# A change to a kernel

A Trainium2 kernel in raw Bass for eight cores. Each change is traced through the code before it is run; then its result is given, and at the end why.

## The inputs

From the reference program:

~~~python
D_MODEL = 1024
BATCH = 8
SEQ = 2048
DEPTH = 4
DEC_BATCH = 32
DEC_SEQ = 64
PAST_LEN = 1024
CHUNK = 64
HEAD_DIM = 64
N_HEADS = 8
KV_HEADS = 2
GROUP = N_HEADS // KV_HEADS
WINDOW = 128
WIN_CHUNKS = WINDOW // CHUNK
ATTN_WIDTH = N_HEADS * HEAD_DIM
KV_WIDTH = KV_HEADS * HEAD_DIM
CONV_DIM = 256
CONV_W = 3
MEM_HEADS = 4
MEM_WIDTH = MEM_HEADS * HEAD_DIM
N_MEM = 256
MIX_WIDTH = ATTN_WIDTH + CONV_DIM + MEM_WIDTH
SPLIT_IDX = [ATTN_WIDTH, ATTN_WIDTH + KV_WIDTH, ATTN_WIDTH + 2 * KV_WIDTH,
             ATTN_WIDTH + 2 * KV_WIDTH + CONV_DIM, ATTN_WIDTH + 2 * KV_WIDTH + 2 * CONV_DIM,
             ATTN_WIDTH + 2 * KV_WIDTH + 3 * CONV_DIM]
IN_WIDTH = ATTN_WIDTH + 2 * KV_WIDTH + 3 * CONV_DIM + MEM_WIDTH
D_FF = ((8 * D_MODEL // 3 + 255) // 256) * 256
EPS = 1e-6
ATTN_SCALE = HEAD_DIM ** -0.5
NEG = -1e30
kernel_name = "hymba_swa_sink_shortconv_memxattn_stream"
def setup_inputs(seed: int = 0) -> dict:
    key = jax.random.key(seed)
    ks = jax.random.split(key, 24)
    f32 = jnp.float32
    nrm = lambda k, shape, scale: jax.random.normal(k, shape, f32) * scale
    gain = lambda k, shape: 1.0 + 0.05 * jax.random.normal(k, shape, f32)
    win_rows = min(WINDOW, PAST_LEN)
    return {
        "x_prompt": nrm(ks[0], (BATCH, SEQ, D_MODEL), 1.0),
        "x_sample": nrm(ks[1], (DEC_BATCH, DEC_SEQ, D_MODEL), 1.0),
        "mem_prompt": nrm(ks[2], (BATCH, N_MEM, D_MODEL), 1.0),
        "cache_win_k": nrm(ks[3], (DEPTH, DEC_BATCH, win_rows, KV_HEADS, HEAD_DIM), 1.0),
        "cache_win_v": nrm(ks[4], (DEPTH, DEC_BATCH, win_rows, KV_HEADS, HEAD_DIM), 1.0),
        "cache_conv": nrm(ks[5], (DEPTH, DEC_BATCH, CONV_W - 1, CONV_DIM), 1.0),
        "cache_mem_k": nrm(ks[6], (DEPTH, DEC_BATCH, N_MEM, MEM_HEADS, HEAD_DIM), 1.0),
        "cache_mem_v": nrm(ks[7], (DEPTH, DEC_BATCH, N_MEM, MEM_HEADS, HEAD_DIM), 1.0),
        "attn_norm_g": gain(ks[8], (DEPTH, D_MODEL)),
        "w_in": nrm(ks[9], (DEPTH, D_MODEL, IN_WIDTH), D_MODEL ** -0.5),
        "q_norm_g": gain(ks[10], (DEPTH, HEAD_DIM)),
        "k_norm_g": gain(ks[11], (DEPTH, HEAD_DIM)),
        "sinks": nrm(ks[12], (DEPTH, N_HEADS), 0.5),
        "conv_w": nrm(ks[13], (DEPTH, CONV_W, CONV_DIM), CONV_W ** -0.5),
        "mem_norm_g": gain(ks[14], (DEPTH, D_MODEL)),
        "w_mem_kv": nrm(ks[15], (DEPTH, D_MODEL, 2 * MEM_WIDTH), D_MODEL ** -0.5),
        "mq_norm_g": gain(ks[16], (DEPTH, HEAD_DIM)),
        "mk_norm_g": gain(ks[17], (DEPTH, HEAD_DIM)),
        "out_norm_g": gain(ks[18], (DEPTH, MIX_WIDTH)),
        "w_out": nrm(ks[19], (DEPTH, MIX_WIDTH, D_MODEL), MIX_WIDTH ** -0.5),
        "ffn_norm_g": gain(ks[20], (DEPTH, D_MODEL)),
        "w_gate_up": nrm(ks[21], (DEPTH, D_MODEL, 2 * D_FF), D_MODEL ** -0.5),
        "w_down": nrm(ks[22], (DEPTH, D_FF, D_MODEL), D_FF ** -0.5),
    }
~~~

## The kernel

This version passes the check below. Parts that the changes do not touch are left out, as marked.

~~~python
import numpy as np
from contextlib import ExitStack
import concourse.bass as bass
import concourse.mybir as mybir
from concourse.bass_utils import run_bass_kernel_spmd
F32 = mybir.dt.float32
BF16 = mybir.dt.bfloat16
AF = mybir.ActivationFunctionType
ALU = mybir.AluOpType
DEPTH = 4
D = 1024
NCORES = 8
NG = 4
T = 576
TP = 512
H = 288
EPS = 1e-6
# ... lines 18 to 24 left out
XBUF = [[0, 1, 2, 3], [4, 5, 6, 7], [8, 9, 0, 1], [2, 3, 4, 5]]
ITEMS = ["w0", "m0", "w1", "w2", "w3", "ws", "m1", "ms"]
NI = len(ITEMS)
BEFORE = [next((t for t in range(s) if ORDER[t] == (ORDER[s][0] - 1, ORDER[s][1])), -1) for s in range(NS)]
MEMSTEP = {1: 1, 3: 2, 5: 3}
INPUTS = ["q0", "cc0", ".q0", "q1", "cx0", ".q1", "q2", "cc1", ".q2", "q3", "cx1", ".q3", "h", "k", "v", ".k", "m0", "cb0", ".m0", "m1", "cb1",
          ".m1"]
FILL = [28, 0, 28, 28, 28, 28, 28, 28, 48, 56]
XSQUARE = (3, 5)
# ... lines 34 to 39 stand in the diff
UPS = ((0, 1), (2, 3))
class Signal:
    def __init__(self, sem, by=1):
        self.sem, self.by, self.n, self.value = sem, by, 0, {}
    def mark(self, *key):
        self.n += self.by
        self.value[key] = self.n
        return self.sem, self.by
    def at(self, *key):
        return self.sem, self.value.get(key, 0)
class Waits:
    def __init__(self, e):
        self.e, self.seen = e, {}
    def wait_ge(self, sem, value):
        if self.e is not None and self.seen.get(sem.name, 0) < value:
            self.seen[sem.name] = value
            self.e.wait_ge(sem, value)
class Nothing:
    def then_inc(self, sem, by):
        return self
    def wait_ge(self, sem, value):
        return self
    def matmul(self, *a, **k):
        return self
    def activation(self, **k):
        return self
    def tensor_tensor(self, **k):
        return self
# ... lines 68 to 75 left out
    def dma_start(self, **k):
        return self
def halves(ap, n=H):
    return ap.rearrange("p (b n) -> p b n", b=2)[:, :, 0:n]
def build_program():
# ... lines 81 to 86 left out
    xT_in = din("xT", [NG, 4, 128, 2 * T])
# ... lines 88 to 118 left out
    with ExitStack() as es:
        def sb(name, shape, dt):
            return es.enter_context(nc.sbuf_tensor(name, shape, dt))
        def signal(name, by=1):
            return Signal(es.enter_context(nc.semaphore(name)), by)
        xp = [sb("x%d" % i, [128, 2, T], F32) for i in range(10)]
        xa = sb("xa", [128, 8, T], BF16)
# ... lines 126 to 128 left out
        kh = sb("kh", [128, T], BF16)
# ... lines 130 to 133 left out
        a_f = sb("a_f", [128, 4, T], F32)
# ... lines 135 to 137 left out
        sq = [sb("sq%d" % i, [128, 2, T], F32) for i in range(2)]
        sqs = [sb("sqs%d" % i, [128, T], BF16) for i in range(2)]
        sqh = sb("sqh0", [128, T], BF16)
        rs = [sb("rs%d" % i, [128, T], F32) for i in range(4)]
# ... lines 142 to 154 left out
        ones1024 = sb("ones1024", [128, 128], BF16)
# ... lines 156 to 159 left out
        mrstd = sb("mrstd", [128, 256], F32)
        act = sb("act", [128, NJ, T], BF16)
        xs = [xa[:].rearrange("p a t -> p (a t)").bitcast(F32)[:, 2 * T * i:2 * T * i + 2 * T].rearrange("p (a t) -> p a t", a=2)
              for i in range(2)]
        ps = [es.enter_context(nc.psum_tensor("ps%d" % i, [128, 1024], F32)) for i in range(4)]
        mm_in, mm_hn, mm_sc, mm_pv = signal("mm_in"), signal("mm_hn"), signal("mm_sc"), signal("mm_pv")
        mm_ns, mm_out, mm_up, mm_dn, mm_mem = signal("mm_ns"), signal("mm_out"), signal("mm_up"), signal("mm_dn"), signal("mm_mem")
        a_uq, a_sqh, a_ln, a_rs, a_v = signal("a_uq"), signal("a_sqh"), signal("a_ln"), signal("a_rs"), signal("a_v")
        a_sq, a_exp, a_dln, a_den, a_silu = signal("a_sq"), signal("a_exp"), signal("a_dln"), signal("a_den"), signal("a_silu")
        a_mem, a_sink, a_cb, a_lift = signal("a_mem"), signal("a_sink"), signal("a_cb"), signal("a_lift")
        v_set, v_uq, v_kf, v_kh, v_stg = signal("v_set"), signal("v_uq"), signal("v_kf"), signal("v_kh"), signal("v_stg")
        v_add, v_sqs, v_xa, v_mx, v_x = signal("v_add"), signal("v_sqs"), signal("v_xa"), signal("v_mx"), signal("v_x")
        v_act, v_pb, v_cb, v_den, v_at = signal("v_act"), signal("v_pb"), signal("v_cb"), signal("v_den"), signal("v_at")
# ... lines 173 to 178 stand in the diff
        st_g, st_p = [signal("st_g%d" % i, 16) for i in range(4)], [signal("st_p%d" % i, 16) for i in range(2)]
        st_y, st_m, st_d = [signal("st_y%d" % i, 16) for i in range(4)], [signal("st_m%d" % i, 16) for i in range(4)], signal("st_d", 16)
# ... lines 181 to 188 stand in the diff
            return gtab[:, l * GL + j: l * GL + j + n]
        def xc(g, c):
            return xp[XBUF[g][c // 2]][:, c % 2, :]
        def xpair(g, i):
            return xp[XBUF[g][i]]
        def mc(c):
            return xp[8 + c // 4][:, c // 2 % 2, 256 * (c % 2):256 * (c % 2) + 256]
        def mpair(i):
            return xp[8 + i // 2][:, i % 2, 0:512]
        def u2(u, n=H):
            return halves(ps[u][:], n)
# ... lines 200 to 238 left out
        def tensor_program(e):
            w = Waits(e)
            free = {}
            def tile(*key, k=8):
                n = place[key]
                width = WD.shape[-1] if key[0] == "dn" else 2048
                w.wait_ge(*ld_w[n % NW].at(n))
                return wb[n % NW][:, 0:width].rearrange("p (k n) -> p k n", k=k)
            def bank(u):
                for b in (u, (u, 0), (u, 1)):
                    if b in free:
                        for sem, value in free[b] if isinstance(free[b], list) else [free[b]]:
                            w.wait_ge(sem, value)
            def half_product(u, b, wv, co, src, si, chunk=None):
                for kc in range(8):
                    if chunk is not None:
                        w.wait_ge(*chunk(kc))
                    m = e.matmul(ps[u][:, 512 * b:512 * b + H], wv[:, kc, co:co + 128], src[:, kc, H * si:H * si + H], start=kc == 0,
                                 stop=kc == 7)
                return m
            def product(u, wv, co, src, sem, by, chunk=None):
                half_product(u, 0, wv, co, src, 0, chunk)
                half_product(u, 1, wv, co, src, 1).then_inc(sem, by)
            def sums(u, ones, src, sem, by, first=True, last=True):
                for si in range(2):
                    m = e.matmul(ps[u][:, 512 * si:512 * si + H], ones[:], src[:, H * si:H * si + H], start=first, stop=last)
                m.then_inc(sem, by)
            def inputs(s):
# ... lines 267 to 272 stand in the diff
                        if s:
                            w.wait_ge(*v_sqs.at(s - 1, "h"))
                            bank(u)
                            sums(u, ones1024, sqs[0], *mm_ns.mark(s - 1, "h"))
                            free[u] = a_ln.at(s - 1, "h")
                        continue
                    if name[0] == ".":
                        w.wait_ge(*a_sqh.at(s, name[1:]))
                        bank(u)
                        sums(u, bd64, sqh, *mm_hn.mark(s, name[1:]))
                        free[u] = a_ln.at(s, name[1:])
                        continue
# ... lines 285 to 290 stand in the diff
                            o = ps[u][:, 128 * tt:128 * tt + 128]
                            for kc in range(8):
                                m = e.matmul(o, xa[:, kc, t0:t0 + 128], wv[:, kc, 128:256], start=kc == 0, stop=kc == 7)
                        m.then_inc(*mm_in.mark(s, name))
                        free[u] = v_stg.at(s, "v")
                    else:
                        product(u, wv, co, xa, *mm_in.mark(s, name), chunk=(lambda kc: v_xa.at(s, kc)) if name == "q0" else None)
                        free[u] = {"q": a_uq, "m": a_uq, "k": v_kf, "cc": a_uq, "cx": v_pb, "cb": a_cb}[name.rstrip("0123")].at(s, name)
                    if s == 0 and name == "cx1":
                        memory(0, 1, 2)
            def memory(l, ua, ub):
                mn = memn(l)
                wv = tile("mem", l, 7)
                bank(ua)
                for c in range(2):
                    for kc in range(8):
                        w.wait_ge(*v_mem.at(l, "n", kc))
                        m = e.matmul(ps[ua][:, 512 * c:512 * c + 256], wv[:, kc, 128 * c:128 * c + 128], mn[kc], start=kc == 0, stop=kc == 7)
                    m.then_inc(*mm_mem.mark(l, "k%d" % c))
                free[ua] = a_mem.at(l, "k1")
                wv = tile("mem", l, 8)
                bank(ub)
                for kt in range(2):
# ... lines 314 to 316 left out
                    m.then_inc(*mm_mem.mark(l, "v%d" % kt))
                free[ub] = a_mem.at(l, "v1")
                bank(ua)
                for c in range(2):
                    w.wait_ge(*a_mem.at(l, "q%d" % c))
                    e.matmul(ps[ua][:, 512 * c:512 * c + 256], bd64[:], sqs[c][:, 0:256], start=True, stop=True).then_inc(
                        *mm_mem.mark(l, "s%d" % c))
                free[ua] = a_mem.at(l, "l1")
            def scores(s, k):
# ... lines 326 to 333 left out
                w.wait_ge(*v_car.at(BEFORE[s]))
# ... lines 335 to 348 left out
                elif item == "ws":
                    w.wait_ge(*ld_c["kcT"].at(s))
# ... lines 351 to 377 left out
            def values(s, k):
                g, l = ORDER[s]
                item = ITEMS[k]
                u = value_bank(s, k)
                bank(u)
                pp = pT[2 * (k % 2):2 * (k % 2) + 2]
                for h in range(2):
                    w.wait_ge(*(v_msk.at(s, k, h) if item in ("w0", "w1", "w2", "w3") else a_exp.at(s, k, h)))
                if item == "ws":
                    w.wait_ge(*ld_c["vc"].at(s))
                    for h in range(2):
                        for kd in range(2):
                            m = e.matmul(ps[u][:, 512 * h:512 * h + 256], vones(4 if kd else 9, h), pTs[h][:, 256 * kd:256 * kd + 256],
                                         start=kd == 0, stop=kd == 1)
                        m.then_inc(*mm_pv.mark(s, k, h))
                elif item == "ms":
                    for i in range(4):
                        w.wait_ge(*ld_mvc[i].at(s))
                    for h in range(2):
                        for c in range(2):
                            for kt in range(2):
                                m = e.matmul(ps[u][:, 512 * h + 64 * c:512 * h + 64 * c + 64], vones(26 + 2 * kt + c, h),
                                             pp[h][:, 0, 128 * c + 64 * kt:128 * c + 64 * kt + 64], start=kt == 0, stop=kt == 1)
                        m.then_inc(*mm_pv.mark(s, k, h))
                elif item[0] == "m":
                    c = int(item[1])
                    w.wait_ge(*v_mem.at(l, "v1"))
                    for h in range(2):
                        for kt in range(2):
                            m = e.matmul(ps[u][:, 512 * h:512 * h + 512], vones(10 + 4 * l + 2 * kt + c, h), pp[h][:, kt, :], start=kt == 0,
                                         stop=kt == 1)
                        m.then_inc(*mm_pv.mark(s, k, h))
                else:
                    p = int(item[1])
                    w.wait_ge(*a_v.at(s))
                    k0 = 0 if 4 * g + p > 0 else 1
                    for h in range(2):
                        for kd in range(k0, 2):
                            vi = p if kd else p - 1 if p else 5 + l
                            m = e.matmul(ps[u][:, 512 * h:512 * h + 512], vones(vi, h), pp[h][:, kd, :], start=kd == k0, stop=kd == 1)
                        m.then_inc(*mm_pv.mark(s, k, h))
                free[u] = [a_dln.at(s, k), v_lift.at(s, k)] if item[0] == "m" else [v_den.at(s, k), a_lift.at(s, k)]
            def down(s):
                free[0, 0] = free[0, 1] = free[0]
                for c in range(8):
                    for si in range(2):
                        for k in range(NJ):
                            if k % 11 == 0:
                                wv = tile("dn", s, c, k // 11, k=11)
# ... lines 427 to 437 left out
            def attention(s):
# ... lines 439 to 452 left out
                for k in range(NI):
# ... lines 454 to 459 left out
                    if k == NI - 2:
                        bank(1)
                        w.wait_ge(*v_sqs.at(s, "a0"))
                        sums(1, ones512, sqs[1], *mm_ns.mark(s, "a0"), last=False)
                        w.wait_ge(*v_sqs.at(s, "a1"))
                        sums(1, ones512, sqs[0], *mm_ns.mark(s, "a1"), first=False)
                        free[1] = a_ln.at(s, "a")
                w.wait_ge(*v_sqs.at(s, "mem"))
# ... lines 468 to 471 left out
            def outputs(s):
                for c in range(8):
                    u = TURN[c % 4]
                    wv = tile("out", s, c // 2)
# ... lines 476 to 483 left out
            def last_outputs():
                s = LAST
                for si in range(2):
                    for c in range(8):
                        b = (8 * si + c) % 7
                        wv = tile("out", s, c // 2)
                        bank((b // 2, b % 2))
                        half_product(b // 2, b % 2, wv, 128 * (c % 2), mx, si, (lambda kc: v_mx.at(s, *(("a", kc) if kc < 4 else (
                            "conv", 1) if kc < 6 else ("mem", kc - 6)))) if c + si == 0 else None).then_inc(*mm_out.mark(s, c, si))
# ... lines 493 to 495 left out
            def last_sums(si):
                w.wait_ge(*v_sqs.at(LAST, "h", si))
                bank((3, 1))
                e.matmul(ps[3][:, 512:512 + H], ones1024[:], sqs[0][:, H * si:H * si + H], start=True, stop=True).then_inc(
                    *mm_ns.mark(LAST, "h", si))
                free[3, 1] = a_ln.at(LAST, "h", si)
            def last_up():
                s = LAST
                for si in range(2):
                    if si:
                        last_sums(1)
                    for j in range(2):
                        wv = tile("up", s, j)
                        for half in range(2):
                            u = UPS[j][half]
                            bank((u, si))
                            m = half_product(u, si, wv, 128 * half, mx, si, (lambda kc: v_mx.at(s, "h", kc, si)) if j + half == 0 else None)
                            if si:
                                m.then_inc(*mm_up.mark(s, j, half))
# ... lines 515 to 526 stand in the diff
                    for half in range(2):
                        u = UPS[j % 2][half]
                        bank(u)
# ... lines 530 to 544 stand in the diff
                if s < LAST:
                    outputs(s)
                    inputs(s + 1)
                else:
                    last_outputs()
                    last_up()
                up(s)
            for _ in down(LAST):
                pass
        def scalar_program(e):
# ... lines 555 to 557 left out
            def ring(key, reader):
                i = turn[0] % 4
                turn[0] += 1
                rs_slot[key] = i
                if i in taken:
                    w.wait_ge(*taken[i])
                taken[i] = reader
                return rs[i]
            def rsqrt(u, key, reader):
                r = ring(key, reader)
                e.activation(out=halves(r[:]), in_=u2(u), func=AF.Ln, bias=EPS).then_inc(*a_ln.mark(*key))
                w.wait_ge(*a_ln.at(*key))
                e.activation(out=r[:], in_=r[:], func=AF.Exp, scale=-0.5).then_inc(*a_rs.mark(*key))
            def square(out, src, *key):
                e.activation(out=out, in_=src, func=AF.Square).then_inc(*a_sq.mark(*key))
            def head(s, name, before=None):
                c = {"q": 0, "m": 4, "c": 6}[name[0]] + int(name[-1])
                w.wait_ge(*mm_in.at(s, name))
                e.activation(out=halves(uq[:, c, :]), in_=u2(bank_of[name]), func=AF.Copy).then_inc(*a_uq.mark(s, name))
                if name[0] != "c":
                    if before is not None:
                        w.wait_ge(*mm_hn.at(s, before))
                    w.wait_ge(*a_uq.at(s, name))
                    e.activation(out=sqh[:], in_=uq[:, c, :], func=AF.Square).then_inc(*a_sqh.mark(s, name))
            def head_norm(s, name):
                w.wait_ge(*mm_hn.at(s, name))
                rsqrt(bank_of["." + name], (s, name), v_stg.at(s, "k") if name == "k" else v_uq.at(s, name))
            def inputs(s):
                sums = [name[1:] for name in INPUTS if name[0] == "."]
                for n, name in enumerate(INPUTS):
                    if name == "h":
                        if s:
                            w.wait_ge(*mm_ns.at(s - 1, "h"))
                            rsqrt(bank_of["h"], (s - 1, "h"), v_mx.at(s - 1, "h", 7))
                    elif name[0] == ".":
                        head_norm(s, name[1:])
                    elif name == "k":
                        w.wait_ge(*v_kf.at(s, "k"))
                        w.wait_ge(*mm_hn.at(s, sums[sums.index("k") - 1]))
                        e.activation(out=sqh[:], in_=kf[:], func=AF.Square).then_inc(*a_sqh.mark(s, "k"))
                    elif name == "v":
                        u = bank_of["v"]
                        w.wait_ge(*mm_in.at(s, "v"))
                        if s:
                            w.wait_ge(*v_car.at(s - 1))
                        e.activation(out=vtok[:, 0:4], in_=ps[u][:, 0:512].rearrange("p (t h n) -> p t h n", t=4, h=2), func=AF.Copy)
                        e.activation(out=vtok[64:128, 4], in_=ps[u][64:128, 512:640].rearrange("p (t n) -> p t n", t=2),
                                     func=AF.Copy).then_inc(*a_v.mark(s))
                    elif name in ("cb0", "cb1"):
                        w.wait_ge(*mm_in.at(s, name))
                        e.activation(out=halves(a_f[:, int(name[2]), :]), in_=u2(bank_of[name]), func=AF.Copy).then_inc(*a_cb.mark(s, name))
                    elif name not in ("cx0", "cx1"):
# ... lines 610 to 615 stand in the diff
                    if name == "cx1" and s == 0:
                        memory(0, 1, 2)
            def memory(l, ua, ub):
                for c in range(2):
                    w.wait_ge(*mm_mem.at(l, "k%d" % c))
                    if l:
                        w.wait_ge(*v_at.at(2 * l - 1, NI - 1))
                    e.activation(out=mst[c], in_=ps[ua][:, 512 * c:512 * c + 256], func=AF.Copy).then_inc(*a_mem.mark(l, "k%d" % c))
                for c in range(2):
                    w.wait_ge(*a_mem.at(l, "k%d" % c))
                    w.wait_ge(*mm_ns.at(2 * l if l else 0, "x1"))
                    e.activation(out=sqs[c][:, 0:256], in_=mst[c], func=AF.Square).then_inc(*a_mem.mark(l, "q%d" % c))
                for kt in range(2):
                    w.wait_ge(*mm_mem.at(l, "v%d" % kt))
                    e.activation(out=mst[2 + kt], in_=ps[ub][:, 512 * kt:512 * kt + 256], func=AF.Copy).then_inc(*a_mem.mark(l, "v%d" % kt))
                for c in range(2):
                    w.wait_ge(*mm_mem.at(l, "s%d" % c))
                    e.activation(out=mrs[c], in_=ps[ua][:, 512 * c:512 * c + 256], func=AF.Ln, bias=EPS).then_inc(*a_mem.mark(l, "l%d" % c))
                for c in range(2):
                    w.wait_ge(*a_mem.at(l, "l%d" % c))
                    e.activation(out=mrs[c], in_=mrs[c], func=AF.Exp, scale=-0.5).then_inc(*a_mem.mark(l, "r%d" % c))
# ... lines 637 to 654 left out
            def weigh(s, k):
# ... lines 656 to 658 left out
                if item[0] == "m":
                    if k > 1:
                        w.wait_ge(*v_at.at(s, k - 2))
# ... lines 662 to 665 left out
                else:
# ... lines 667 to 670 left out
                    w.wait_ge(*v_den.at(s, k))
# ... lines 672 to 674 left out
                e.activation(out=d[:, 0:n], in_=d[:, 0:n], func=AF.Exp, scale=-1.0).then_inc(*a_den.mark(s, k))
            def xsquare(s, i):
                w.wait_ge(*x_ready(s, i))
                w.wait_ge(*mm_in.at(s - 1, "cb1"))
                if i > 1:
                    w.wait_ge(*v_add.at(s, "x%d" % (i - 1)))
                square(xs[1 if i == 0 else 0], xpair(ORDER[s][0], i)[:], s, "x%d" % i)
# ... lines 682 to 695 left out
            def attention(s):
# ... lines 697 to 706 left out
                for k in range(NI):
                    if k + 1 < NI:
                        exps(s, k + 1)
                    if s == 0 and k == 0:
                        w.wait_ge(*mm_ns.at(s, "conv"))
                        rsqrt(0, (s, "conv"), v_mx.at(s, "conv", 1))
                    if k == NI - 1:
                        w.wait_ge(*mm_ns.at(s, "a1"))
# ... lines 715 to 717 left out
                    if k == NI - 2:
                        w.wait_ge(*v_at.at(s, ITEMS.index("ws")))
                        w.wait_ge(*v_sqs.at(s, "conv"))
                        square(sq[1][:], a_f[:, 0:2, :], s, "a0")
                        w.wait_ge(*v_add.at(s - 1, "h3"))
# ... lines 723 to 727 left out
                w.wait_ge(*v_at.at(s, NI - 1))
                w.wait_ge(*v_sqs.at(s, "a0"))
# ... lines 730 to 732 left out
                w.wait_ge(*mm_ns.at(s, "mem"))
                rsqrt(2, (s, "mem"), v_mx.at(s, "mem", 1))
            def outputs(s):
                if s < LAST:
                    for c in range(2):
                        xsquare_last(s + 1, c)
                    w.wait_ge(*mm_ns.at(s + 1, "x1"))
# ... lines 740 to 749 left out
            def last_norm():
                s = LAST
                r = ring((s, "h"), v_mx.at(s, "h", 7, 1))
                w.wait_ge(*v_sqs.at(s, "mem"))
                w.wait_ge(*v_sqs.at(s, "a1"))
                w.wait_ge(*mm_in.at(s, "cb1"))
                for si in range(2):
                    t = slice(H * si, H * si + H)
                    for i in range(4):
                        w.wait_ge(*v_x.at("out", s, 2 * i + 1, si))
                        e.activation(out=squares4[i][:, :, t], in_=xpair(ORDER[s][0], i)[:, :, t], func=AF.Square).then_inc(
                            *a_sq.mark(s, "h%d" % i, si))
                    w.wait_ge(*mm_ns.at(s, "h", si))
                    e.activation(out=r[:, t], in_=ps[3][:, 512:512 + H], func=AF.Ln, bias=EPS).then_inc(*a_ln.mark(s, "h", si))
                    w.wait_ge(*a_ln.at(s, "h", si))
                    e.activation(out=r[:, t], in_=r[:, t], func=AF.Exp, scale=-0.5).then_inc(*a_rs.mark(s, "h", si))
            w.wait_ge(*ld_g.at())
# ... lines 767 to 785 stand in the diff
                if s < LAST:
                    outputs(s)
                    inputs(s + 1)
                else:
                    last_norm()
                up(s)
        def vector_program(e):
            w = Waits(e)
            def scale(out, in_, col, r, sem, by):
                e.scalar_tensor_tensor(out=out, in0=in_, scalar=col, in1=r, op0=ALU.mult, op1=ALU.mult).then_inc(sem, by)
            def rsb(*key):
                w.wait_ge(*a_rs.at(*key))
                return rs[rs_slot.get(key, 0)]
            def fold(src, o, *key):
                e.tensor_tensor(out=sqs[o][:], in0=src[:, 0, :], in1=src[:, 1, :], op=ALU.add).then_inc(*v_sqs.mark(*key))
            def gather(two, *key):
                e.tensor_tensor(out=two[1][:], in0=two[1][:], in1=two[0][:], op=ALU.add).then_inc(*v_add.mark(*key))
# ... lines 803 to 807 left out
            def inputs(s):
                g, l = ORDER[s]
                for n, name in enumerate(INPUTS):
# ... lines 811 to 818 left out
                    elif name == "k":
                        w.wait_ge(*mm_in.at(s, "k"))
                        w.wait_ge(*st_g[0].at(s - 1))
                        w.wait_ge(*st_g[2].at(s - 1))
                        e.tensor_copy(out=halves(kf[:]), in_=u2(bank_of["k"])).then_inc(*v_kf.mark(s, "k"))
# ... lines 824 to 827 left out
                    elif name == "v":
                        u = bank_of["v"]
                        w.wait_ge(*a_v.at(s))
                        if g == NG - 1:
                            w.wait_ge(*st_g[3].at(s - 2))
                            e.tensor_copy(out=stg[0][:], in_=ps[u][:, 384:512]).then_inc(*v_stg.mark(s, "vp"))
                        w.wait_ge(*st_g[1].at(s - 1))
                        e.tensor_copy(out=stg[1][64:128, :], in_=ps[u][64:128, 512:640]).then_inc(*v_stg.mark(s, "v"))
# ... lines 836 to 840 left out
            def hgather(s, i):
                w.wait_ge(*a_sq.at(s, "h%d" % i))
                w.wait_ge(*v_add.at(s, "h%d" % (i - 1)))
# ... lines 844 to 990 left out
            def attention(s):
# ... lines 992 to 998 left out
                w.wait_ge(*a_sq.at(s, "conv"))
                w.wait_ge(*mm_ns.at(s - 1, "h"))
                fold(sq[1], 0, s, "conv")
                masks(s, 0)
                for k in range(NI):
# ... lines 1004 to 1017 left out
                    if k == NI - 2:
                        w.wait_ge(*a_sq.at(s, "a0"))
                        w.wait_ge(*mm_ns.at(s, "x1"))
                        fold(sq[1], 1, s, "a0")
                        w.wait_ge(*a_sq.at(s, "a1"))
                        w.wait_ge(*mm_ns.at(s, "conv"))
# ... lines 1024 to 1027 left out
                w.wait_ge(*a_sq.at(s, "mem"))
                w.wait_ge(*mm_ns.at(s, "a0"))
# ... lines 1030 to 1033 left out
                if g < NG - 1:
                    e.tensor_copy(out=kcar[l][:], in_=kh[:, 384:512])
                    e.tensor_copy(out=vcar[l], in_=vtok[:, 3]).then_inc(*v_car.mark(s))
                if more:
                    xgather(s + 1, 2)
# ... lines 1039 to 1042 left out
                if more:
                    w.wait_ge(*v_add.at(s + 1, "x2"))
                    e.tensor_tensor(out=xs[1][:, 0, :], in0=xs[1][:, 0, :], in1=xs[1][:, 1, :], op=ALU.add).then_inc(*v_add.mark(s + 1, "xp"))
                xadds(16)
            def xgather(s, i):
                if i == 1:
                    w.wait_ge(*a_sq.at(s, "x0"))
                w.wait_ge(*a_sq.at(s, "x%d" % i))
                if i > 1:
# ... lines 1052 to 1061 stand in the diff
                w.wait_ge(*a_sq.at(s, "x3", 1))
# ... lines 1063 to 1068 stand in the diff
                w.wait_ge(*mm_in.at(s - 1, "cb1"))
                for c in range(c0, c1):
                    w.wait_ge(*x_ready(s, c // 2))
                    scale(xa[:, c, :], xc(g, c), gcol(l, c), r[:], *v_xa.mark(s, c))
            def hadd(s, c):
                g, l = ORDER[s]
                o = halves(xc(g, c))
                w.wait_ge(*mm_out.at(s, c))
                w.wait_ge(*x_ready(s, c // 2))
                e.tensor_tensor(out=o, in0=u2(TURN[c % 4]), in1=o, op=ALU.add).then_inc(*v_x.mark("out", s, c))
            def outputs(s):
                more = s < LAST
                if more:
                    xfold(s + 1)
# ... lines 1083 to 1090 left out
                w.wait_ge(*a_sq.at(s, "h0"))
                w.wait_ge(*a_sq.at(s, "h1"))
# ... lines 1093 to 1095 left out
            def last_outputs():
                s = LAST
                g, l = ORDER[s]
                for si in range(2):
# ... lines 1100 to 1106 left out
                    w.wait_ge(*v_add.at(s, "h3", si))
                    w.wait_ge(*mm_ns.at(s, "a1"))
                    t = slice(H * si, H * si + H)
                    e.tensor_tensor(out=sqs[0][:, t], in0=sq[1][:, 0, t], in1=sq[1][:, 1, t], op=ALU.add).then_inc(*v_sqs.mark(s, "h", si))
                last_scale(1, 0, 8)
            def last_hadd(c, si):
# ... lines 1113 to 1116 left out
                e.tensor_tensor(out=o, in0=ps[b // 2][:, 512 * (b % 2):512 * (b % 2) + H], in1=o, op=ALU.add).then_inc(
                    *v_x.mark("out", LAST, c, si))
            def last_gather(i, si):
                t = slice(H * si, H * si + H)
                w.wait_ge(*a_sq.at(LAST, "h0", si))
                w.wait_ge(*a_sq.at(LAST, "h%d" % i, si))
                if i > 1:
                    w.wait_ge(*v_add.at(LAST, "h%d" % (i - 1), si))
                e.tensor_tensor(out=sq[1][:, :, t], in0=sq[1][:, :, t], in1=squares4[i][:, :, t], op=ALU.add).then_inc(
                    *v_add.mark(LAST, "h%d" % i, si))
            def last_scale(si, c0, c1):
                g, l = ORDER[LAST]
                t = slice(H * si, H * si + H)
                w.wait_ge(*a_rs.at(LAST, "h", si))
# ... lines 1131 to 1134 left out
            def up(s):
                for j in range(NJ):
# ... lines 1137 to 1140 left out
                    e.tensor_tensor(out=halves(act[:, j, :]), in0=u2(UPS[j % 2][1]), in1=halves(rs[rs_slot.get((s, "silu", j), 0)][:]),
# ... lines 1142 to 1144 left out
            for ones, v in ((ones1024, 1.0 / 1024), (ones512, 1.0 / 512), (ones256, 1.0 / 256)):
                e.memset(ones[:], v)
            e.memset(bd64[:], 0.0).then_inc(*v_set.mark("bd64"))
            e.memset(vall[:, :, 1, :], 1.0)
            for h in range(2):
                e.memset(pTs[h][:], 0.0)
            e.memset(vtok[:, 4], 0.0)
            w.wait_ge(*v_set.at("bd64"))
# ... lines 1153 to 1164 stand in the diff
                convolution(0, part)
            for s in range(NS):
                attention(s)
                if s < LAST:
                    outputs(s)
                    inputs(s + 1)
                else:
# ... lines 1172 to 1175 left out
        def gpsimd_program(e):
            w = Waits(e)
            for n, key in enumerate(tiles):
                if key[0] == "in" and key[2] == 3:
                    caches(e, w, key[1])
                if key[0] == "memn":
                    continue
                src = WD[ORDER[key[1]][1], key[3], key[2]] if key[0] == "dn" else WA[
# ... lines 1184 to 1191 stand in the diff
            w.wait_ge(*mm_pv.at(s - 1, NI - 1, 1))
            e.dma_start(out=kcT[:], in_=kcT_in[l, g]).then_inc(*ld_c["kcT"].mark(s))
            e.dma_start(out=vc, in_=vc_in[l, g].rearrange("p (h n) -> p h n", h=2)).then_inc(*ld_c["vc"].mark(s))
            e.dma_start(out=mkcT[:], in_=mkcT_in[l, g].rearrange("(c p) k -> p c k", p=128)).then_inc(*ld_c["mkcT"].mark(s))
            for i in range(4):
                kt, c = i // 2, i % 2
                e.dma_start(out=mvc[:, i], in_=mvc_in[l, g, 128 * kt:128 * kt + 128, 128 * c:128 * c + 128].rearrange(
                    "p (h n) -> p h n", h=2)).then_inc(*ld_mvc[i].mark(s))
        def sync_program(e):
            w = Waits(e)
            def load_x(g, i):
                b = XBUF[g][i]
                e.dma_start(out=xp[b][:], in_=xT_in[g, i]).then_inc(*ld_x[b].mark(g))
            def heads_out(s):
# ... lines 1206 to 1211 left out
                w.wait_ge(*v_ptl.at(s, 0))
                e.dma_start(out=o_cs[l, :, :, g, :], in_=ptl[0][:]).then_inc(*st_p[0].mark(s))
                if g == NG - 1:
                    w.wait_ge(*v_ptl.at(s, 1))
# ... lines 1216 to 1220 left out
            def memory_out(l):
                for c in range(2):
                    w.wait_ge(*v_mem.at(l, "f%d" % c))
                    e.dma_start(out=o_mk[l, c], in_=mst[c]).then_inc(*st_m[c].mark(l))
                for kt in range(2):
                    w.wait_ge(*a_mem.at(l, "v%d" % kt))
                    e.dma_start(out=o_mv[l, 128 * kt:128 * kt + 128, :], in_=mst[2 + kt]).then_inc(*st_m[2 + kt].mark(l))
            def store_y(s):
                g = ORDER[s][0]
                if g == 0:
                    w.wait_ge(*v_mem.at(DEPTH - 1, "n", 7))
# ... lines 1232 to 1234 left out
                if g < 2:
                    load_x(g + 2, 0)
                    load_x(g + 2, 1)
                for i in range(4):
                    if s == LAST and i == 3:
                        for c, t0, t1, si in ((0, 0, T, 1), (1, 0, H, 0), (1, H, T, 1)):
                            w.wait_ge(*v_x.at("dn", s, 6 + c, si))
                            e.dma_start(out=yT[g, 3, :, T * c + t0:T * c + t1], in_=xpair(g, 3)[:, c, t0:t1]).then_inc(*st_y[3].mark(g, c, si))
                        continue
                    w.wait_ge(*v_x.at("dn", s, 2 * i + 1, 1))
                    e.dma_start(out=yT[g, i], in_=xpair(g, i)[:]).then_inc(*st_y[i].mark(g))
                    if g < 2 and i == 1:
                        for h in range(2):
# ... lines 1248 to 1255 stand in the diff
            memory_out(0)
            for i in range(4):
                load_x(1, i)
            heads_out(0)
            for l in range(L):
                for g in range(NG):
                    e.dma_start(out=o_ks[l, g, :, 0:64], in_=kcT_in[l, g, :, 64:128]).then_inc(*st_d.mark(l, g, 0))
# ... lines 1263 to 1298 left out
def _prep_shared(inp):
# ... lines 1300 to 1325 left out
    def cols(v):
# ... lines 1327 to 1346 left out
def _prep_core(inp, core):
    L = DEPTH
    xp = np.asarray(inp["x_prompt"][core], np.float32)
    xs = np.asarray(inp["x_sample"][4 * core:4 * core + 4], np.float32)
# ... lines 1351 to 1379 left out
    for core in range(NCORES):
# ... lines 1381 to 1395 left out
    for core in range(NCORES):
# ... lines 1397 to 1411 left out
~~~

## The check

Each version is built for the chip and then run in the instruction-level simulator with its race detector on. The run must end, and the outputs must be finite and agree with the reference within bounds. A version can fail by a data race, a semaphore race, a deadlock, NaN or inf, wrong values, a read of memory that it has not written, or a refusal by the build. The simulator fills memory that was never written with NaN and refuses most reads of bytes that still belong to an earlier tile.

## Change 1, to the kernel above

~~~diff
--- before.py
+++ after.py
@@ -34,6 +34,7 @@
 H3 = 3
 HADD = (2, 6)
 XADD = (12, 13, 14)
+FIRST = ("q0", "q1", "cc0")
 SQ_FIRST = False
 CONV = 5
 TURN = (3, 2, 0, 1)
@@ -173,6 +174,7 @@
         v_msk, v_car, v_ptl, v_cnv, v_mem, v_lift = [signal(n) for n in ("v_msk", "v_car", "v_ptl", "v_cnv", "v_mem", "v_lift")]
         ld_w = [signal("ld_w%d" % i, 16) for i in range(NW)]
         ld_x = [signal("ld_x%d" % i, 16) for i in range(10)]
+        ld_h = [signal("ld_h%d" % i, 16) for i in range(4)]
         ld_g, ld_cv, ld_c = signal("ld_g", 16), signal("ld_cv", 16), {k: signal("ld_" + k, 16) for k in ("kcT", "vc", "mkcT")}
         ld_mvc = [signal("ld_mvc%d" % i, 16) for i in range(4)]
         ld_m = [signal("ld_m%d" % i, 16) for i in range(4)]
@@ -181,8 +183,10 @@
         stores = st_g + st_p + st_y + st_m + [st_d]
         signals = [mm_in, mm_hn, mm_sc, mm_pv, mm_ns, mm_out, mm_up, mm_dn, mm_mem, a_uq, a_sqh, a_ln, a_rs, a_v, a_sq, a_exp, a_dln,
                    a_den, a_silu, a_mem, a_sink, a_cb, a_lift, v_lift, v_set, v_uq, v_kf, v_kh, v_stg, v_add, v_sqs, v_xa, v_mx, v_x, v_act, v_pb, v_cb,
-                   v_den, v_at, v_msk, v_car, v_ptl, v_cnv, v_mem, ld_g, ld_cv] + ld_w + ld_x + list(ld_c.values()) + ld_mvc + ld_m + stores
+                   v_den, v_at, v_msk, v_car, v_ptl, v_cnv, v_mem, ld_g, ld_cv] + ld_w + ld_x + ld_h + list(ld_c.values()) + ld_mvc + ld_m + stores
         squares4 = [sq[1], sq[0], xs[0], xs[1]]
+        first4 = [sq[1], sq[0], a_f[:, 0:2, :], a_f[:, 2:4, :]]
+        folds4 = [sqs[0], sqs[1], sqh, kh]
         rs_slot = {}
         bank_of = {name: TURN[i % 4] for i, name in enumerate(INPUTS)}
         def gcol(l, j, n=1):
@@ -267,6 +271,12 @@
                 g, l = ORDER[s]
                 cols = {"q0": (0, 0), "q1": (0, 128), "q2": (1, 0), "q3": (1, 128), "k": (2, 0), "v": (2, 128), "m0": (6, 0),
                         "m1": (6, 128), "cc0": (4, 0), "cc1": (4, 128), "cx0": (5, 0), "cx1": (5, 128), "cb0": (3, 0), "cb1": (3, 128)}
+                if s == 0:
+                    first_sums(0)
+                    first_sums(1)
+                    for name in FIRST:
+                        half_product(bank_of[name], 0, tile("in", 0, cols[name][0]), cols[name][1], xa, 0,
+                                     (lambda kc: v_xa.at(0, "h", kc)) if name == "q0" else None)
                 for name in INPUTS:
                     u = bank_of[name]
                     if name == "h":
@@ -285,6 +295,12 @@
                     t, co = cols[name]
                     wv = tile("in", s, t)
                     bank(u)
+                    if s == 0 and name in FIRST:
+                        half_product(u, 1, wv, co, xa, 1, (lambda kc: v_xa.at(0, kc)) if name == "q0" else None).then_inc(*mm_in.mark(s, name))
+                        free[u] = a_uq.at(s, name)
+                        if name == "q0":
+                            tokens()
+                        continue
                     if name == "v":
                         for tt in range(5):
                             t0 = 128 * tt if tt < 4 else 448
@@ -515,12 +531,15 @@
                                 free[u] = v_act.at(s, j) if half else a_silu.at(s, j)
             def xsums(s):
                 bank(1)
-                if s == 0:
-                    w.wait_ge(*v_sqs.at(s, "x0"))
-                    sums(1, ones1024, sqs[0], *mm_ns.mark(s, "x0"), last=False)
                 w.wait_ge(*v_sqs.at(s, "x1"))
-                sums(1, ones1024, sqs[1], *mm_ns.mark(s, "x1"), first=s > 0)
+                sums(1, ones1024, sqs[1], *mm_ns.mark(s, "x1"))
                 free[1] = a_ln.at(s, "x")
+            def first_sums(si):
+                for i in range(4):
+                    w.wait_ge(*v_sqs.at(0, "x", i, si))
+                    m = e.matmul(ps[0][:, 512 * si:512 * si + H], ones1024[:], folds4[i][:, H * si:H * si + H], start=i == 0, stop=i == 3)
+                m.then_inc(*mm_ns.mark(0, "x%d" % si))
+                free[0, si] = a_ln.at(0, "x", si)
             def up(s):
                 for j in range(2 if s == LAST else 0, NJ):
                     wv = tile("up", s, j)
@@ -530,15 +549,14 @@
                         product(u, wv, 128 * half, mx, *mm_up.mark(s, j, half), chunk=(lambda kc: v_mx.at(s, "h", kc)) if j + half == 0 else None)
                         free[u] = v_act.at(s, j) if half else a_silu.at(s, j)
             def tokens():
+                bank(0)
                 for i in range(4):
                     w.wait_ge(*a_mem.at("t", i))
                     for j in range(2):
-                        m = e.matmul(ps[1][:, 0:256], ones1024[:], sqs[i % 2][:, 256 * j:256 * j + 256], start=i + j == 0, stop=i + j == 4)
+                        m = e.matmul(ps[0][:, 0:256], ones1024[:], folds4[i][:, 256 * j:256 * j + 256], start=i + j == 0, stop=i + j == 4)
                     m.then_inc(*mm_mem.mark("t", i))
-                free[1] = a_mem.at("tl")
+                free[0] = a_mem.at("tl")
             w.wait_ge(*v_set.at())
-            xsums(0)
-            tokens()
             inputs(0)
             for s in range(NS):
                 attention(s)
@@ -610,6 +628,11 @@
                         head(s, name, None if name in ("q0", "cc0", "cc1") else sums[sums.index(name) - 1])
                     if n == 0 and s:
                         hsquare(s - 1, 2)
+                    if n == 0 and s == 0:
+                        w.wait_ge(*mm_mem.at("t", 3))
+                        e.activation(out=mrstd[:], in_=ps[0][:, 0:256], func=AF.Ln, bias=EPS).then_inc(*a_mem.mark("tl"))
+                        w.wait_ge(*a_mem.at("tl"))
+                        e.activation(out=mrstd[:], in_=mrstd[:], func=AF.Exp, scale=-0.5).then_inc(*a_mem.mark("tr"))
                     if n == H3 and s:
                         w.wait_ge(*v_add.at(s - 1, "h2"))
                         square(sq[0][:], xpair(ORDER[s - 1][0], 3)[:], s - 1, "h3")
@@ -767,19 +790,19 @@
             for l in range(L):
                 m = e.activation(out=esink[:, 4 * l:4 * l + 4], in_=gcol(l, 42, 4), func=AF.Exp)
             m.then_inc(*a_sink.mark())
-            for i in range(4):
-                xsquare(0, i)
-            w.wait_ge(*mm_ns.at(0, "x1"))
-            rsqrt(1, (0, "x"), v_xa.at(0, 7))
+            r = ring((0, "x"), v_xa.at(0, 7))
+            for si in range(2):
+                t = slice(H * si, H * si + H)
+                for i in range(4):
+                    w.wait_ge(*(ld_x[XBUF[0][i]].at(0) if si else ld_h[i].at()))
+                    e.activation(out=first4[i][:, :, t], in_=xpair(0, i)[:, :, t], func=AF.Square).then_inc(*a_sq.mark(0, "x", i, si))
+                w.wait_ge(*mm_ns.at(0, "x%d" % si))
+                e.activation(out=r[:, t], in_=ps[0][:, 512 * si:512 * si + H], func=AF.Ln, bias=EPS).then_inc(*a_ln.mark(0, "x", si))
+                w.wait_ge(*a_ln.at(0, "x", si))
+                e.activation(out=r[:, t], in_=r[:, t], func=AF.Exp, scale=-0.5).then_inc(*a_rs.mark(0, "x", si))
             for i in range(4):
                 w.wait_ge(*ld_m[i].at())
-                if i > 1:
-                    w.wait_ge(*mm_mem.at("t", i - 2))
-                e.activation(out=sqs[i % 2][:, 0:512], in_=mpair(i), func=AF.Square).then_inc(*a_mem.mark("t", i))
-            w.wait_ge(*mm_mem.at("t", 3))
-            e.activation(out=mrstd[:], in_=ps[1][:, 0:256], func=AF.Ln, bias=EPS).then_inc(*a_mem.mark("tl"))
-            w.wait_ge(*a_mem.at("tl"))
-            e.activation(out=mrstd[:], in_=mrstd[:], func=AF.Exp, scale=-0.5).then_inc(*a_mem.mark("tr"))
+                e.activation(out=folds4[i][:, 0:512], in_=mpair(i), func=AF.Square).then_inc(*a_mem.mark("t", i))
             inputs(0)
             for s in range(NS):
                 attention(s)
@@ -1052,10 +1075,6 @@
                     w.wait_ge(*v_add.at(s, "x%d" % (i - 1)))
                 gather(xs, s, "x%d" % i)
             def xfold(s):
-                if s == 0:
-                    w.wait_ge(*a_sq.at(s, "x3"))
-                    fold(xs[0], 1, s, "x1")
-                    return
                 w.wait_ge(*a_sq.at(s, "x3", 0))
                 w.wait_ge(*v_add.at(s, "xp"))
                 e.tensor_tensor(out=xs[1][:, 0, :], in0=xs[1][:, 0, :], in1=xs[0][:, 0, :], op=ALU.add).then_inc(*v_add.mark(s, "x3"))
@@ -1063,6 +1082,19 @@
                 w.wait_ge(*v_add.at(s, "x3"))
                 w.wait_ge(*mm_ns.at(s - 1, "mem"))
                 e.tensor_tensor(out=sqs[1][:], in0=xs[1][:, 0, :], in1=xs[0][:, 1, :], op=ALU.add).then_inc(*v_sqs.mark(s, "x1"))
+            def first_folds(si):
+                t = slice(H * si, H * si + H)
+                for i in range(4):
+                    w.wait_ge(*a_sq.at(0, "x", i, si))
+                    e.tensor_tensor(out=folds4[i][:, t], in0=first4[i][:, 0, t], in1=first4[i][:, 1, t], op=ALU.add).then_inc(
+                        *v_sqs.mark(0, "x", i, si))
+            def first_scale(si):
+                t = slice(H * si, H * si + H)
+                w.wait_ge(*a_rs.at(0, "x", si))
+                r = rs[rs_slot.get((0, "x"), 0)]
+                for c in range(8):
+                    w.wait_ge(*(ld_x[XBUF[0][c // 2]].at(0) if si else ld_h[c // 2].at()))
+                    scale(xa[:, c, t], xc(0, c)[:, t], gcol(0, c), r[:, t], *(v_xa.mark(0, c) if si else v_xa.mark(0, "h", c)))
             def xscale(s, c0, c1):
                 g, l = ORDER[s]
                 r = rsb(s, "x")
@@ -1153,12 +1185,10 @@
             e.memset(bd64[0:64, 0:64], 1.0 / 64)
             e.memset(bd64[64:128, 64:128], 1.0 / 64).then_inc(*v_set.mark())
             w.wait_ge(*ld_g.at())
-            xgather(0, 1)
-            xgather(0, 2)
-            w.wait_ge(*v_add.at(0, "x2"))
-            fold(xs[1], 0, 0, "x0")
-            xfold(0)
-            xscale(0, 0, 8)
+            first_folds(0)
+            first_scale(0)
+            first_folds(1)
+            first_scale(1)
             memory_tokens(0)
             inputs(0)
             for part in (4, 5):
@@ -1184,8 +1214,8 @@
                     key[1] if key[0] == "mem" else ORDER[key[1]][1], key[2] + {"in": 0, "mem": 0, "out": 9, "up": 13}[key[0]]]
                 if n >= NW:
                     w.wait_ge(*emptied(n - NW))
-                if n == 0:
-                    w.wait_ge(*ld_x[XBUF[0][2]].at(0))
+                if n < 2:
+                    w.wait_ge(*(ld_x[XBUF[0][2]].at(0) if n else ld_h[3].at()))
                 e.dma_start(out=wb[n % NW][:, 0:src.shape[-1]], in_=src).then_inc(*ld_w[n % NW].mark(n))
         def caches(e, w, s):
             g, l = ORDER[s]
@@ -1248,8 +1278,12 @@
                             w.wait_ge(*st_y[h].at(g))
                             load_x(g + 2, 2 + h)
             e.dma_start(out=gtab[:], in_=gtab_in).then_inc(*ld_g.mark())
-            for i in range(4):
-                load_x(0, i)
+            for si in range(2):
+                t = slice(H * si, H * si + H)
+                for i in range(4):
+                    b = XBUF[0][i]
+                    e.dma_start(out=xp[b][:, :, t], in_=xT_in[0, i].rearrange("p (a t) -> p a t", a=2)[:, :, t]).then_inc(
+                        *(ld_x[b].mark(0) if si else ld_h[i].mark()))
             for i in range(4):
                 e.dma_start(out=mpair(i), in_=memT_in[i]).then_inc(*ld_m[i].mark())
             e.dma_start(out=cv[:], in_=cv_in).then_inc(*ld_cv.mark())
~~~

### Trace

1. The hunks, in order.
 - `FIRST = ("q0", "q1", "cc0")` is a constant.
 - `ld_h` is four new DMA semaphores, added to `signals`.
 - `first4` aliases `sq[1]`, `sq[0]` and the two halves of `a_f`; `folds4` aliases `sqs[0]`, `sqs[1]`, `sqh`, `kh`.
 - TensorE `inputs`: at s=0, `first_sums` for both halves, then half-0 products of q0, q1, cc0 in ps3, ps1, ps2; their half-1 products run inside the loop, with `tokens()` after q0.
 - `xsums` loses its s=0 part; `first_sums(si)` writes ps0, bank si; `tokens` moves from ps1 to ps0 and reads `folds4`.
 - ScalarE `inputs`: the `mrstd` Ln/Exp moves behind the n==0 head.
 - ScalarE start: half-wise squares, Ln, Exp, then memory-token squares into `folds4[i][:, 0:512]`.
 - VectorE: `xfold` loses its s=0 case; `first_folds` and `first_scale` are added.
 - GpSimd: tile 0 waits for `ld_h[3]`, tile 1 for `ld_x`.
 - Sync: x of group 0 is loaded in two halves.

2. Loads. First halves mark `ld_h[i]` to 16, second halves mark `ld_x[b]` to 16. Does one semaphore count two DMAs in flight? No: each half has its own. The column ranges are 0:288 and 288:576 of both planes, which together cover T=576. The ScalarE and VectorE waits choose `ld_x if si else ld_h[i]`, matching the bytes each half reads.

3. Opening sums. With si=0, ScalarE squares into `first4[i][:, :, 0:288]`, VectorE folds into `folds4[i][:, 0:288]`, and TensorE adds i=0..3 into ps0[:, 0:288] with start at i=0 and stop at i=3. With si=1 the target is ps0[:, 512:800], the second 2 KiB bank. Can the Ln of bank 0 collide with matmuls into bank 1? The banks differ, and the Trainium skill (PSUM) puts the collision at the same bank and quadrant. Closed.

4. Is there a cycle? TensorE runs `first_sums(1)` before any product and needs `v_sqs(0,"x",i,1)`. VectorE emits that after `first_scale(0)`, which needs `a_rs(0,"x",0)`, which ScalarE gives after `mm_ns(0,"x0")`, marked by `first_sums(0)`. ScalarE then squares si=1 and waits for `mm_ns(0,"x1")`. Every arrow points backwards, so there is no cycle.

5. Scaling. `v_xa` runs 1..8 for ("h", c), then 9..16 for c. The half-0 q0 product waits for 1..8 in turn; q1 and cc0 follow on the same queue. The half-1 q0 product waits for 9..16. VectorE writes xa columns 288: while TensorE reads 0:288, which are disjoint. In `r`, ScalarE writes columns 288: while VectorE reads 0:288, also disjoint. `xs` aliases xa but is no longer used at the start.

6. Banks. INPUTS positions 0, 1, 3 give q0 → ps3, cc0 → ps2, q1 → ps1. Their half-0 banks are untouched until then. `tokens` calls `bank(0)`, which finds `free[0, 0]` and `free[0, 1]` and waits for both `a_ln(0,"x",si)`. Then it writes ps0[:, 0:256], start at i+j=0, stop at i+j=4. `free[0] = a_mem.at("tl")` holds back `.q0`, the next user of ps0. Closed. Weight-tile release (`emptied`) is in left-out lines.

7. Memory-token squares on ScalarE. They overwrite all four `folds4` buffers in columns 0:512. Could TensorE still be reading the x folds? ScalarE passed `mm_ns(0,"x1")`, marked on the last matmul of `first_sums(1)`, before the first such square. The old wait `mm_mem.at("t", i - 2)` is gone, but four separate buffers replace two, so it is not needed among these squares themselves.

8. The next writers of those four buffers matter after `tokens`. `tokens` reads them at TensorE: `w.wait_ge(*a_mem.at("t", i))`, then two matmuls with `folds4[i][:, 256 * j:256 * j + 256]`.
 - sqs[0], sqs[1]: written by ScalarE `memory(0)` at cx1, after its `mm_mem.at("t", 3)` wait. Ordered.
 - kh: its head value is formed after `a_rs(0,"k")`, which ScalarE produces long after the same wait; the exact kh line is left out, but this norm is its input.
 - sqh: `head(0, "q0")` writes it. Does that come before or after the wait?

9. The ScalarE order at n=0. The branch for q0 first calls `head(s, name, None ...)`. Only afterwards comes `if n == 0 and s == 0: w.wait_ge(*mm_mem.at("t", 3))`. Inside `head`: wait `mm_in.at(0,"q0")`; Copy to `uq`; `before` is None, so no `mm_hn` wait; wait own `a_uq`; then `e.activation(out=sqh[:], in_=uq[:, c, :], func=AF.Square)`. That writes all 576 columns of `sqh`.

10. The TensorE order at the same place. q0's half-1 product increments `mm_in(0,"q0")`; then `tokens()` runs. Its i=2 matmuls read sqh[:, 0:512], after `a_mem("t",2)`. The increment that releases ScalarE's `head` precedes these reads. Does another wait order the `sqh` write after them? ScalarE's waits before it are `ld_m[i]`, `mm_in(0,"q0")` and its own `a_uq`. None comes from `mm_mem("t", 2)` or later. The first such wait, `mm_mem("t", 3)`, stands behind the write. In the other direction, nothing in `tokens` waits for `a_sqh`. So a TensorE read and a ScalarE write of the same `sqh` bytes are unordered.

11. Could the old code hide this? Before, `tokens` used only `sqs[0]` and `sqs[1]`, and ran before `inputs(0)`; ScalarE waited for `mm_mem("t",3)` before `inputs(0)`. The buffer and the wait have both moved, which opens the gap. In time, the matmuls may often finish during the Copy, so values could come out right; the ordering is still missing. The Trainium skill (architecture) says engines run in parallel and synchronise only through semaphores.

12. Remaining places. `a_f`: ScalarE's cb0 copy comes after `mm_ns(0,"x1")`, which follows the folds of `a_f`. `mrstd`: its Exp waits for `tl`, and VectorE's `memory_tokens` stands after `first_scale(1)`, with no cycle visible: ScalarE's `mm_in(0,"q0")` does not depend on it. All new operands lie in SBUF or in a single PSUM bank, with 288 or 256 columns.

13. Weighing. Deadlock, PSUM collision and unwritten reads close on the printed lines. The one fault is `sqh`: q0's Square against the i=2 matmuls of `tokens`, unordered on every schedule. With a race detector on, the forecast is a data race reported there, ahead of any effect on values.

Verdict before the run: it fails with a data race (chance of passing: 6 in 100).

### Result

The version failed with a data race.

~~~text
RaceCondition: Single-core race (core 0)
WRITE(sqh0) without proper synchronization with prior op READ(sqh0) which is PE instruction #45, but this WRITE is only synchronized with PE instructions through #40.
Prior Instruction I-122 :  PE Matmult out=[dt.float32@ps0_set:[[1024, 128], [1, 256]]] in=[dt.bfloat16@sqh0_set:[[576, 128], [1, 256]], dt.bfloat16@ones1024_set:[[128, 128], [1, 128]]] start_tensor_calc=False stop_tensor_calc=False tile_size=(128, 128) tile_position=(0, 0) 
Current Instruction I-28484 : ACT Activation out=[dt.bfloat16@sqh0_set:[[576, 128], [1, 576]]] in=[dt.bfloat16@uq_set:[[4608, 128], [1, 576]], 0, 1, 0] func=ActivationFunctionType.Square  update:S[a_sqh]++1
~~~

## Trying a fix

Steps 9 and 10 found it. PE #45 is the i=2, j=0 matmul of `tokens` on `sqh`; #40 is the last half-1 q0 matmul, which marks `mm_in`. The ACT Square I-28484 needs `mm_mem.at("t", 3)` ahead of it, leaving the q0 Copy early.

~~~diff
--- before.py
+++ after.py
@@ -597,4 +597,6 @@
                         w.wait_ge(*mm_hn.at(s, before))
                     w.wait_ge(*a_uq.at(s, name))
+                    if s == 0 and name == "q0":
+                        w.wait_ge(*mm_mem.at("t", 3))
                     e.activation(out=sqh[:], in_=uq[:, c, :], func=AF.Square).then_inc(*a_sqh.mark(s, name))
             def head_norm(s, name):
~~~

The wait covers every `tokens` read of `sqh`. It cannot close a cycle: `tokens` needs only `a_mem("t", i)` and `a_ln(0,"x",si)`, both given by ScalarE before `head`, and never `a_sqh`. ScalarE's later wait for the same count is already met. `sqs` and `cb0` writes stay behind it. The remaining risk is a fault this race hid, likely in the left-out `kh` write or tile release, which is judged small. Chance of passing: 87 in 100.

The patched version passed the check.

The pass confirms that one wait closes the race and that the full order has no deadlock; the patched version was not run on a chip. It cures the fault and gives up only the overlap of q0's Square with the token sums. "needs `mm_mem.at("t", 3)`" is too strong: `mm_mem.at("t", 2)` already follows both `sqh` reads. The forecast's `kh` and tile-release risk was a guess at left-out lines.

## Why change 1 failed

The deciding rule, from the message, is that a write must be synchronised with the earlier read, not merely with a matmul before it on the same queue. Before the change, `tokens` read only `sqs`, and ScalarE waited for its last sum before `inputs(0)`. The Trainium skill (architecture page) says engines run in parallel unless a semaphore separates them. A chip could therefore feed q0's squares into the sum behind `mrstd`; not run.

The trace in hindsight. The forecast was right, and by the real cause, found in steps 9 and 10.

Three side statements are false. Step 10: "ScalarE's waits before it are `ld_m[i]`, `mm_in(0,"q0")` and its own `a_uq`"; `ld_g`, `ld_h`, `ld_x`, `mm_ns(0,"x0")`, `mm_ns(0,"x1")` and `a_ln` also precede it, though none follows the `tokens` reads. Step 12: "with 288 or 256 columns"; the token squares write 512 columns, and the opening squares 2 planes of 288. Step 13: "Deadlock, PSUM collision and unwritten reads close on the printed lines"; the deadlock part also hangs on `emptied`, which step 6 had noted as left out.

Step 8 on `kh` and step 6 on `emptied` rested on left-out lines. The patched version passed, so in the simulator those doubts, the cycle question and the bank waits of step 6 are settled.

To carry over. When a change gives an existing scratch buffer a second use or moves its reader, find the buffer's next writer on another engine, and check that the write is ordered after the last of those reads and not merely after an earlier instruction on the reader's queue.
